# A change to a kernel

A Trainium2 kernel in Tile. Each change is traced through the code before it is run; then its result is given, and at the end why.

## The inputs

From the reference program:

~~~python
D_MODEL = 1024
BATCH = 1
SEQ = 2048
DEPTH = 1
DEC_BATCH = 8
DEC_SEQ = 16
PAST_LEN = 1024
CHUNK = 64
Q_BLOCK = 128
D_MIX = D_MODEL
SB_WIDTH = D_MIX // 2
SB_HEAD_DIM = 64
SB_HEADS = SB_WIDTH // SB_HEAD_DIM
HG_WIDTH = D_MIX - SB_WIDTH
HG_HEAD_DIM = 128
HG_HEADS = HG_WIDTH // HG_HEAD_DIM
SPLIT_WIDTHS = [SB_WIDTH] * 4 + [HG_WIDTH] * 4
D_IN = sum(SPLIT_WIDTHS)
DEEPNORM_ALPHA = (2 * DEPTH) ** 0.25
DEEPNORM_BETA = (8 * DEPTH) ** -0.25
LN_EPS = 1e-5
RMS_EPS = 1e-6
kernel_name = "stickbreak_hgrn2_deepnorm_stream_step"
_first_inputs = setup_inputs
_narrow_inputs = setup_inputs
~~~

The reference program's inputs, by name, type and shape:

~~~text
x_prompt: float32 [1, 2048, 1024]
x_sample: float32 [8, 16, 1024]
cache_k: float32 [1, 8, 8, 1024, 64]
cache_v: float32 [1, 8, 8, 1024, 64]
state_s: float32 [1, 8, 4, 128, 128]
w_in: float32 [1, 1024, 4096]
w_out: float32 [1, 1024, 1024]
lb_logits: float32 [2, 512]
hgrn_norm_g: float32 [1, 512]
ln_g: float32 [1, 1024]
ln_b: float32 [1, 1024]
~~~

## The kernel

This version passes the check below. Parts that the changes do not touch are left out, as marked.

~~~python
from contextlib import ExitStack
import numpy as np
import concourse.bass as bass
import concourse.tile as tile
from concourse import mybir
from concourse._compat import with_exitstack
F32 = mybir.dt.float32
F32R = mybir.dt.float32r
U8 = mybir.dt.uint8
AF = mybir.ActivationFunctionType
ALU = mybir.AluOpType
PSUM = bass.MemoryType.PSUM
DRAM = bass.MemoryType.DRAM
P = 128
DM = 1024
KT = DM // P
T = 2048
NB, TS = 8, 16
PAST = 1024
H, DH = 8, 64
HG, DG = 4, 128
ALPHA = 2.0 ** 0.25
LN_EPS = 1e-5
RMS_EPS = 1e-6
LEVELS = (1, 2, 4, 8, 16, 32, 64)
BLK = 32
EB = 2
PRE = 2
NL = LEVELS.index(BLK)
TW = 384
TX = T + P
CW = 512
PASSES = ((0, 4), (4, 6), (6, 8))
HRATE = 1.0
SRATE = 0.95
CRATE = 2
ORATE = 0.9
QA, KA, VA, GA, QH, FH, IH, GH = (512 * i for i in range(8))
def constants():
    i = np.arange(P)
    s, t = i[:, None], i[None, :]
    x = s ^ t
    lev = np.stack([(s < t) & (x >= m) & (x < 2 * m) for m in LEVELS[:NL]] + [s == t], 1)
    f = lambda a: np.ascontiguousarray(a, dtype=np.float32)
    c = {
        "ident": f(s == t),
        "ntri": f(np.where(t < s, 0.0, -2.0 ** 66)),
        "levels": f(lev),
        "tri16": f(np.arange(TS)[None, :] < (i % TS)[:, None]),
        "hmask": f((i // TS)[:, None] == np.arange(H)[None, :]),
    }
    return c
@with_exitstack
def stream_step_kernel(ctx: ExitStack, tc: tile.TileContext, x_prompt, x_sample, cache_k, cache_v, state_s,
                       w_in, w_out, lb_logits, hgrn_norm_g, ln_g, ln_b,
                       ident_d, ntri_d, levels_d, tri16_d, hmask_d,
                       y_prompt, y_sample, k_prompt, v_prompt, s_prompt, k_sample, v_sample, s_sample):
    nc = tc.nc
    ctx.enter_context(tc.manual_schedule())
    mm, act, dve, pool, dma = nc.tensor.matmul, nc.scalar, nc.vector, nc.gpsimd, nc.sync
    ALLOC = lambda name, bufs=1, **k: tc.tile_pool(name=name, bufs=bufs, **({} if "space" in k and k["space"] == DRAM
                                                                             else {"reuse_waits": "tile"}), **k)
    f32 = lambda ap: ap.bitcast(F32)
    cst = ctx.enter_context(ALLOC("cst"))
    scr = ctx.enter_context(ALLOC("scr", space=DRAM))
    ident = cst.tile([P, P], F32, name="ident")
    dma.dma_start(ident, ident_d)
    identr = cst.tile([P, P], F32R, name="identr")
    ntri = cst.tile([P, P], F32R, name="ntri")
    ones = cst.tile([P, P], F32R, name="ones")
    pool.memset(f32(ones), 1.0)
    lev = cst.tile([P, NL + 1, P], U8, name="lev")
    hmask = cst.tile([P, H], F32, name="hmask")
    qT_d = scr.tile([4, 2, P, TX], F32, name="qT_d")
    kT_d = scr.tile([4, 2, P, TX], F32, name="kT_d")
    gT_d = scr.tile([4, P, TX], F32, name="gT_d")
    ks_d = scr.tile([P, 512], F32, name="ks_d")
    vs_d = scr.tile([P, 512], F32, name="vs_d")
    v_d = scr.tile([TX, H, P], F32, name="v_d")
    mx_d = [scr.tile([P, TX], F32, name=f"mx_d{e}") for e in range(KT)]
    nhalf = cst.tile([P, 4], F32, name="nhalf")
    pool.memset(nhalf, -0.5)
    vecs = cst.tile([P, 12], F32, name="vecs")
    lb = cst.tile([P, HG], F32, name="lb")
    oml = cst.tile([P, HG], F32, name="oml")
    ng = vecs[:, 8:12]
    def copy(eng, dst, src):
        if eng is act:
            act.copy(dst, src)
        elif eng is pool:
            pool.tensor_scalar(dst, src, 1.0, None, ALU.mult)
        else:
            eng.tensor_copy(dst, src)
    def split(eng_hi, eng_lo, hi, lo, src):
        copy(eng_hi, hi, src)
        eng_lo.tensor_tensor(lo, src, f32(hi), ALU.subtract)
    late = []
    def defer(fn, n=2):
        late.append([n, fn])
    def tick():
        for d in late:
            d[0] -= 1
        while late and late[0][0] <= 0:
            late.pop(0)[1]()
    def rsqrt(dst, src, scale, eps):
        pool.tensor_scalar(dst, src, scale, eps, ALU.mult, ALU.add)
        pool.tensor_tensor(dst, dst, nhalf[:, :dst.shape[1]], ALU.pow)
    def bc(ap, n):
        return ap.unsqueeze(2).to_broadcast([ap.shape[0], ap.shape[1], n])
    LZ = 3
    LS = 2
    SB = 2 * LZ + 2
    PB = 4
    GO = 1
    jobs = [(h, g0, g1) for g0, g1 in PASSES for h in range(H)]
    units = []
    first = {}
    for job, (h, g0, g1) in enumerate(jobs):
        first[job] = len(units)
        for G in range(g0, g1):
            first.setdefault((h, G // 2), len(units))
            nk = (2 * G + 2) * P
            for lo in range((nk - 1) // CW * CW, -1, -CW):
                units.append((job, G, lo, min(lo + CW, nk), lo + CW >= nk, lo == 0))
    NU = len(units)
    NS = 90
    HOLD = 1
    MG = 1
    SH0 = pool
    SH1 = dve
    KE = pool
    WE = dve
    SE = dve
    Ks, Vs, Qs, Gs, Os, U = {}, {}, {}, {}, {}, {}
    todo = {}
    later, later2, later3 = [], [], []
    def at(step, fn):
        todo.setdefault(max(step, -LZ - 9), []).append(fn)
    def load_k(job, i):
        h, g0, g1 = jobs[job]
        c = (g1 - 1) // 4 - i
        if c < 0:
            return
        if i == 0:
            Ks[job] = (wn if job == 0 else stk).tile([P, T], F32R, name="kst", tag="kst" if job else "wh")
        p, o = h // 2, (h % 2) * DH
        cs = slice(c * 1024, min((c + 1) * 1024, g1 * 256))
        for r in range(2):
            dma.dma_start(f32(Ks[job])[r * DH:(r + 1) * DH, cs], kT_d[p][r, o:o + DH, cs])
    def load_v(job, i):
        h, g0, g1 = jobs[job]
        c = (g1 - 1) // 4 - i
        if c < 0:
            return
        if i == 0:
            Vs[job] = stk.tile([P, 16, P], F32R, name="vst", tag="vst")
        b0, b1 = c * 8, min((c + 1) * 8, g1 * 2)
        dma.dma_start(f32(Vs[job])[:, b0:b1], v_d[b0 * P:b1 * P, h, :].rearrange("(b p) c -> p b c", p=P))
    def load_q(h, g):
        p, o = h // 2, (h % 2) * DH
        if h == g == 0:
            Qs["pre"] = wn.tile([P, 2, 2, 512], F32R, name="qr", tag="wl")
        q = Qs["pre"][:, g] if h == 0 and g < 2 else qk.tile([P, 2, 512], F32R, name="qr", tag="qr")
        cs = slice(g * 512, (g + 1) * 512)
        for r in range(2):
            dma.dma_start(f32(q)[r * DH:(r + 1) * DH], qT_d[p][:, o:o + DH, cs].rearrange("a d t -> d a t"))
        Qs[(h, g)] = q
    hg_ctx, wn_ctx = ExitStack(), ExitStack()
    wn = wn_ctx.enter_context(ALLOC("wn", side="right"))
    with ExitStack() as ph:
        E = lambda *a, **k: ph.enter_context(ALLOC(*a, **k))
        R = lambda *a, **k: hg_ctx.enter_context(ALLOC(*a, side="right", **k))
        hp = R("hp", 2)
        hw = R("hw", 2)
        stp = R("stp")
        xt = E("xt")
        wp = E("wp", 2)
        xr = E("xr", 2)
        ev = E("ev", 2)
        st = [[stp.tile([P, P], F32, name=f"st{h}_{j}") for j in range(2)] for h in range(HG)]
        pp = E("pp", 2, space=PSUM)
        pt = R("pt", 2, space=PSUM)
        psc = R("psc", 2, space=PSUM)
        pho = R("pho", 2, space=PSUM)
        x_s = x_sample.rearrange("b t d -> (b t) d")
        TILES = {0: [(0, 384), (384, 384), (768, 384)], 1: [(0, 384), (384, 384), (768, 256)]}
        def tok0(half, t):
            return T if half == 0 and t >= 1024 else half * 1024 + t
        def spans(half, t0, n):
            if half == 0 and t0 + n > 1024:
                return [(0, t0, 1024 - t0), (1024 - t0, T, t0 + n - 1024)]
            return [(0, half * 1024 + t0, n)]
        A = [(KA, 0), (QA, 0), (VA, 0), (GA, 0), (VA, 2), (KA, 1), (QA, 1), (GA, 1),
             (KA, 2), (QA, 2), (GA, 2), (KA, 3), (QA, 3), (GA, 3)]
        order = []
        for half in range(2):
            a = list(A)
            take = [3, 3, 2, 6]
            for h in range(HG):
                if h % 2 == 0:
                    order.append((half, IH, h))
                order += [(half, sec, h) for sec in (FH, QH, GH)]
                order += [(half, *a.pop(0)) for _ in range(take[h])]
        wide = lambda sec: sec in (VA, IH)
        loads = []
        for i, (half, sec, j) in enumerate(order):
            for c in range(2 if wide(sec) else 1):
                loads.append((i, c))
        raws = {}
        nload = [0]
        def load_raw(upto):
            while nload[0] < len(loads) and nload[0] < upto:
                i, c = loads[nload[0]]
                half, sec, j = order[i]
                c0 = sec + j * P
                if wide(sec):
                    r = wp.tile([P, 4, 2 * P], F32, name="wr", tag="wr")
                    dma.dma_start(r, w_in[0][c * 512:(c + 1) * 512, c0:c0 + 2 * P].rearrange("(k p) c -> p k c", p=P))
                else:
                    r = wp.tile([P, KT, P], F32, name="wr", tag="wr")
                    dma.dma_start(r, w_in[0][:, c0:c0 + P].rearrange("(k p) c -> p k c", p=P))
                raws[(i, c)] = r
                nload[0] += 1
        wts = {}
        first_load = {}
        for n_, (i, c) in enumerate(loads):
            first_load.setdefault(i, n_)
        def split_w(i):
            if i >= len(order):
                return
            w = wide(order[i][1])
            m = 2 if w else 1
            hi = (wn if w else wp).tile([P, KT, m * P], F32R, name="wh", tag="wh", bufs=1 if w else 2)
            lo = (wn if w else wp).tile([P, KT, m * P], F32R, name="wl", tag="wl", bufs=1 if w else 2)
            for c in range(m):
# ... lines 236 to 238 left out
                for e in range(2):
                    ks, kr = slice(4 * c + n * e, 4 * c + n * e + n), slice(n * e, n * e + n)
                    split(act, dve if i == 0 and e else pool, hi[:, ks], lo[:, ks], r[:, kr])
            wts[i] = hi, lo
        xT = {}
        xraw = {}
        def load_x(half, b):
            if b >= (9 if half == 0 else 8) or (half, b) in xraw:
                return
            r = xr.tile([P, DM], F32, name=f"x{half}_{b}", tag="x")
            t = tok0(half, b * P)
            dma.dma_start(r, x_s if t == T else x_prompt[0, t:t + P, :])
            xraw[(half, b)] = r
        def prep_x(half, i):
            t0, n = TILES[half][i]
            xh = xt.tile([P, KT, TW], F32R, name="xh", tag=f"xh{i}")
            xl = xt.tile([P, KT, TW], F32R, name="xl", tag=f"xl{i}")
            xT[i] = xh, xl
            for b in range(t0 // P, (t0 + n) // P):
# ... lines 258 to 260 left out
                for k4 in range(2):
                    ps = pt.tile([P, 4, P], F32, name="xT", tag="pt")
                    for k in range(4):
                        c = (k4 * 4 + k) * P
                        nc.tensor.transpose(ps[:, k], r[:, c:c + P], ident)
                    o = b * P - t0
                    dst = lambda z: z[:, k4 * 4:k4 * 4 + 4, o:o + P]
                    split(act, dve, dst(xh), dst(xl), ps)
                    yield
        def pe_T(i, o, n, w):
            (wh, wl), (xh, xl) = w, xT[i]
            for k in range(KT):
                mm(o, wh[:, k], xh[:, k, :n], start=k == 0, stop=False)
                mm(o, wh[:, k], xl[:, k, :n], start=False, stop=False)
                mm(o, wl[:, k], xh[:, k, :n], start=False, stop=k == KT - 1)
                if k in (2, 5):
                    yield
        def pe_N(i, o, b, w):
            (wh, wl), (xh, xl) = w, xT[i]
            ts = slice(b * P, (b + 1) * P)
            for k in range(KT):
                mm(o, xh[:, k, ts], wh[:, k], start=k == 0, stop=False)
                mm(o, xh[:, k, ts], wl[:, k], start=False, stop=False)
                mm(o, xl[:, k, ts], wh[:, k], start=False, stop=k == KT - 1)
                if k == 3:
                    yield
        def silu_to(dst, o, n, scalar=None):
            sg = ev.tile([P, TW], F32, name="sg", tag="sg", bufs=1)
            act.activation(sg[:, :n], o, AF.Sigmoid)
            if scalar is None:
                dve.tensor_tensor(dst, o, sg[:, :n], ALU.mult)
            else:
                dve.scalar_tensor_tensor(dst, o, scalar, sg[:, :n], ALU.mult, ALU.mult)
        def evac_T(half, sec, j, i, o, n, hg):
            t0 = TILES[half][i][0]
            if sec == FH:
                f = hg["f"][:, t0:t0 + n]
                act.activation(f, o, AF.Sigmoid)
                dve.tensor_scalar(f, f, oml[:, j:j + 1], lb[:, j:j + 1], ALU.mult, ALU.add)
            elif sec == QH:
# ... lines 301 to 303 left out
            else:
                e = ev.tile([P, TW], F32, name="ev", tag="ev")
# ... lines 306 to 308 left out
                else:
                    e2 = ev.tile([P, 2, TW], F32R, name="e2", tag="e2", bufs=EB)
                    eh, el = e2[:, 0], e2[:, 1]
                    split(act, dve, eh[:, :n], el[:, :n], o)
                    d = (qT_d if sec == QA else kT_d)[j]
                    out = [(d[0], f32(eh)), (d[1], f32(el))]
                    if sec == KA:
                        act.copy(e[:, :n], o)
                for a, c, m in spans(half, t0, n):
                    for d, r in out:
# ... lines 319 to 321 left out
        def k_natural(half, j, t0, n, e):
            nb = n // P
            ps = pt.tile([P, 4, P], F32, name="kn", tag="pt")
            for b in range(nb):
                nc.tensor.transpose(ps[:, b], e[:, b * P:(b + 1) * P], ident)
            kn = ev.tile([P, 3, P], F32, name="kn", tag="kn")
            act.copy(kn[:, :nb], ps[:, :nb])
            defer(lambda: k_store(half, j, t0, n, kn))
        def k_store(half, j, t0, n, kn):
            for a, c, m in spans(half, t0, n):
                b0, bn = a // P, m // P
                if c == T:
                    dma.dma_start(ks_d[:, j * P:(j + 1) * P], kn[:, b0])
                    continue
                for hh in range(2):
                    dma.dma_start(k_prompt[0, 0, 2 * j + hh, c:c + m].rearrange("(b p) d -> p b d", p=P),
                                  kn[:, b0:b0 + bn, hh * DH:(hh + 1) * DH])
        def evac_N(half, sec, j, i, b, o, hg):
# ... lines 340 to 344 left out
            vt = ev.tile([P, 256], F32, name="vt", tag="kn")
            vs = ev.tile([P, 4, 2, DH], F32R, name="vs", tag="e2", bufs=EB)
            o4 = o.rearrange("t (h d) -> t h d", d=DH)
            if tok0(half, t) < T:
                split(act, dve, vs[:, :, 0], vs[:, :, 1], o4)
            act.copy(vt, o)
            defer(lambda: v_store(j, tok0(half, t), vt, vs))
        def v_store(j, r0, vt, vs):
            if r0 < T:
                dma.dma_start(v_d[r0:r0 + P, 2 * j:2 * j + 4], f32(vs).rearrange("t h a d -> t h (a d)"))
            v3 = vt.rearrange("t (h d) -> t h d", d=DH)
            if r0 == T:
                dma.dma_start(vs_d[:, j * P:j * P + 256], vt)
            if r0 < T:
                dma.dma_start(v_prompt[0, 0, 2 * j:2 * j + 4, r0:r0 + P].rearrange("h t d -> t h d"), v3)
        def hgrn(half, h, hg, t0, nch):
            n = nch * P
            smp = half == 0 and t0 + n > 1024
            npr = nch - 1 if smp else nch
            c0 = t0 // P
            q, f, g = (hg[a][:, t0:t0 + n] for a in "qfg")
            iv = lambda c: hg["i"][:, c0 + c]
            ch = lambda a, c: a[:, c * P:(c + 1) * P]
            if smp:
                s0 = xr.tile([P, NB, P], F32, name="s0", tag="x")
                dma.dma_start(s0, state_s[0, :, h].rearrange("b d e -> d b e"))
            kS = hw.tile([P, TW], F32, name="kS", tag="kS")[:, :n]
            dve.tensor_scalar(kS, f, -1.0, 1.0, ALU.mult, ALU.add)
            sc = hw.tile([P, 3, P], F32, name="sc", tag="sc")
            dp = hw.tile([P, TW], F32, name="dp", tag="kN")[:, :n]
            dh = hw.tile([P, TW], F32R, name="dh", tag="dh")[:, :n]
            dl = hw.tile([P, TW], F32R, name="dl", tag="dl")[:, :n]
# ... lines 377 to 380 left out
            def scores(k):
                ps = psc.tile([P, 4, P], F32, name="ps", tag="ps")
                for c in range(k):
                    mm(ps[:, c], ch(kS, c), ch(q, c), start=True, stop=True)
                return ps[:, :k]
            tot = f
            tot16 = None
            for li, m in enumerate(LEVELS):
                k = nch if m < TS else npr
                if m < BLK:
                    ps = scores(k)
                    dve.copy_predicated(sc[:, :k], lev[:, li:li + 1].to_broadcast([P, k, P]), ps)
                else:
                    ps = psc.tile([P, 4, P], F32, name="ps", tag="ps")
                    for s0_ in range(0, P, 2 * m):
                        for c in range(k):
                            mm(ps[s0_:s0_ + m, c, :m], kS[:, c * P + s0_:c * P + s0_ + m],
                               q[:, c * P + s0_ + m:c * P + s0_ + 2 * m], start=True, stop=True)
                    for s0_ in range(0, P, 2 * m):
                        dve.tensor_copy(sc[s0_:s0_ + m, :k, s0_ + m:s0_ + 2 * m], ps[s0_:s0_ + m, :k, :m])
                nn = k * P
                q4 = q[:, :nn].rearrange("p (b two m) -> p b two m", two=2, m=m)
                k4 = kS[:, :nn].rearrange("p (b two m) -> p b two m", two=2, m=m)
                t3 = tot[:, :nn // m].rearrange("p (b two) -> p b two", two=2)
                dve.tensor_tensor(q4[:, :, 1], q4[:, :, 1], bc(t3[:, :, 0], m), ALU.mult)
                dve.tensor_tensor(k4[:, :, 0], k4[:, :, 0], bc(t3[:, :, 1], m), ALU.mult)
                nt = hw.tile([P, TW // 2 // m], F32, name=f"tot{m}", tag=f"tot{m}")[:, :nn // (2 * m)]
                dve.tensor_tensor(nt, t3[:, :, 0], t3[:, :, 1], ALU.mult)
                tot = nt
                if m == 8:
                    tot16 = nt
                if m == 2:
                    copy(act, dh, dp)
                if m == 4:
                    pool.tensor_tensor(dl, dp, f32(dh), ALU.subtract)
                yield
            ps = psc.tile([P, 4, P], F32, name="ps", tag="ps")[:, :nch]
            mm(ps, ones, dh, start=True, stop=False)
            mm(ps, ones, dl, start=False, stop=True)
            dve.copy_predicated(sc[:, :nch], lev[:, NL:NL + 1].to_broadcast([P, nch, P]), ps)
            pk = pt.tile([P, 4, P], F32, name="pk", tag="pt")
            for c in range(nch):
                nc.tensor.transpose(pk[:, c], ch(kS, c), ident)
            kN = hw.tile([P, 3, P], F32, name="kN", tag="kN")
            act.copy(kN[:, :nch], pk[:, :nch])
            if smp:
                qz = xr.tile([P, NB, P], F32, name="qz", tag="x")
                pool.memset(qz, 0.0)
                for b in range(NB):
                    pool.tensor_copy(qz[:, b, b * TS:(b + 1) * TS], ch(q, npr)[:, b * TS:(b + 1) * TS])
            yield
            po = pho.tile([P, 4, P], F32, name="po", tag="po")
            pu = pt.tile([P, 4, P], F32, name="pu", tag="pt")
            for c in range(npr):
                mm(pu[:, c], kN[:, c], iv(c), start=True, stop=True)
            olds = []
            tmp = hw.tile([P, 2, P], F32, name="stt", tag="stt")
            cur = st[h][(c0 // 3 + half) % 2]
            for c in range(npr):
                olds.append(cur)
                new = tmp[:, c] if c < npr - 1 else st[h][(c0 // 3 + half + 1) % 2]
                if half == 0 and c0 + c == 0:
                    dve.tensor_copy(new, pu[:, c])
                else:
                    dve.scalar_tensor_tensor(new, cur, tot[:, c:c + 1], pu[:, c], ALU.mult, ALU.add)
                cur = new
            yield
            for c in range(npr):
                only = half == 0 and c0 + c == 0
                mm(po[:, c], sc[:, c], iv(c), start=True, stop=only)
                if not only:
                    mm(po[:, c], ch(q, c), olds[c], start=False, stop=True)
            if smp:
                c = npr
                mm(po[:, c], sc[:, c], iv(c), start=True, stop=False)
                for b in range(NB):
                    mm(po[:, c], qz[:, b], s0[:, b], start=False, stop=b == NB - 1)
            ms = hw.tile([P, 4], F32, name="ms", tag="ms")
            sq = hw.tile([P, P], F32, name="sq", tag="sq", bufs=1)
            for c in range(nch):
                act.activation(sq, po[:, c], AF.Square, accum_out=ms[:, c:c + 1])
            yield
            rs = hw.tile([P, 4], F32, name="rs", tag="rs")
            rsqrt(rs[:, :nch], ms[:, :nch], 1.0 / DG, RMS_EPS)
            yield
            on = hw.tile([P, 3, P], F32, name="on", tag="on", bufs=1)
            dve.tensor_tensor(on[:, :nch], po[:, :nch], bc(rs[:, :nch], P), ALU.mult)
            yield
            pq = pt.tile([P, 4, P], F32, name="pq", tag="pt")
            for c in range(nch):
                nc.tensor.transpose(pq[:, c], on[:, c], ident)
            mo = hw.tile([P, 3, P], F32, name="mo", tag="mo")
            dve.tensor_tensor(mo[:, :nch], pq[:, :nch], g.rearrange("p (c t) -> p c t", t=P), ALU.mult)
            mf = mo.rearrange("p c t -> p (c t)")
            for a, c, m in spans(half, t0, n):
                defer(lambda a=a, c=c, m=m: dma.dma_start(mx_d[4 + h][:, c:c + m], mf[:, a:a + m]), 2)
            if half == 1 and t0 + n == 1024:
                dma.dma_start(s_prompt[0, 0, h], st[h][(c0 // 3 + half + 1) % 2])
            if smp:
                yield
                iz = qz
                pool.tensor_tensor(iz, iv(npr).unsqueeze(1).to_broadcast([P, NB, P]), bc(hmask, P), ALU.mult)
                yield
                for b in range(NB):
                    if b % 4 == 0:
                        pb = psc.tile([P, 4, P], F32, name="pb", tag="ps")
                        mm(pb, kN[:, npr], iz[:, b:b + 4], start=True, stop=True)
                    o = npr * P // TS + b
                    dve.scalar_tensor_tensor(s0[:, b], s0[:, b], tot16[:, o:o + 1], pb[:, b % 4], ALU.mult, ALU.add)
                defer(lambda: dma.dma_start(s_sample[0, :, h].rearrange("b d e -> d b e"), s0), 2)
        def small():
            levf = xr.tile([P, NB, P], F32, name="levf", tag="x")[:, :NL + 1]
            dma.dma_start(levf, levels_d)
            dma.dma_start(hmask, hmask_d)
            vraw = cst.tile([12, P], F32, name="vraw")
            dma.dma_start(vraw[0:8, :], lb_logits.rearrange("r (h p) -> (r h) p", p=P))
            dma.dma_start(vraw[8:12, :], hgrn_norm_g[0].rearrange("(h p) -> h p", p=P))
            nt_raw = xr.tile([P, P], F32, name="nt_raw", tag="x")
            dma.dma_start(nt_raw, ntri_d)
            pool.tensor_copy(lev, levf)
            copy(pool, identr, ident)
            copy(pool, ntri, nt_raw)
            pv = pt.tile([P, 512], F32, name="pv", tag="pt")
            nc.tensor.transpose(pv[:, :12], vraw, ident[:12, :12])
            dve.tensor_copy(vecs, pv[:, :12])
            mx = cst.tile([P, HG], F32, name="lbmx")
            ee = cst.tile([P, 2, HG], F32, name="lbe")
            den = cst.tile([P, HG], F32, name="lbd")
            dve.tensor_tensor(mx, vecs[:, 0:4], vecs[:, 4:8], ALU.max)
            for r in range(2):
                dve.tensor_tensor(ee[:, r], vecs[:, 4 * r:4 * r + 4], mx, ALU.subtract)
            act.activation(ee, ee, AF.Exp)
            dve.tensor_tensor(den, ee[:, 0], ee[:, 1], ALU.add)
            dve.reciprocal(den, den)
            dve.tensor_tensor(lb, ee[:, 0], den, ALU.mult)
            dve.tensor_scalar(oml, lb, -1.0, 1.0, ALU.mult, ALU.add)
        chains = []
        credit = [0.0]
        def step_chain():
            if not chains:
                return False
            g = chains.pop(0)
            done = next(g[1], 0) == 0
            if not done:
                chains.insert(min(1, len(chains)), g)
            return True
        RATE = HRATE
        prep = []
        def run_prep(n):
            while prep and n:
                if next(prep[0], 0) == 0:
                    prep.pop(0)
                else:
                    n -= 1
        def weave(rate):
            tick()
            run_prep(1)
            credit[0] = min(credit[0] + rate, 2.0)
            while credit[0] >= 1.0 and step_chain():
                credit[0] -= 1.0
        def drain(upto):
            while any(c[0] <= upto for c in chains):
                step_chain()
                tick()
        def gen1(g):
            for _ in g:
                yield 1
        load_x(0, 0)
        load_raw(2)
        load_x(0, 1)
        pend = []
        prep.extend(gen1(prep_x(0, i)) for i in range(3))
        run_prep(2)
        split_w(0)
        run_prep(PRE)
        hgs = {}
        ihs = {}
        for i, (half, sec, j) in enumerate(order):
            hg = None
            if sec == IH:
                drain(4 * half + j - 2)
                for c in range(2):
                    ihs[j + c] = hp.tile([P, 9, P], F32, name="hi", tag="hi", bufs=3)
                hg = [ihs[j], ihs[j + 1]]
            elif sec in (FH, QH, GH):
                if sec == FH:
                    drain(4 * half + j - 2)
                    hgs[j] = {a: hp.tile([P, 3 * TW], F32, name=f"h{a}", tag=f"h{a}") for a in "qfg"}
# ... lines 569 to 573 left out
                load_k(0, 0)
                load_q(0, 0)
                load_q(0, 1)
            if last:
                drain(4 * half + 3)
                load_x(1, 0)
                load_x(1, 1)
            for ti, (t0, n) in enumerate(TILES[half]):
                if wide(sec):
                    for b in range(n // P):
                        ps = pp.tile([P, 512], F32, name="pj", tag="pj")
                        o = ps[:, :256]
                        for _ in pe_N(ti, o, b, w):
                            weave(RATE)
                        evac_N(half, sec, j, ti, b, o, hg)
                        weave(RATE)
                else:
                    ps = pp.tile([P, 512], F32, name="pj", tag="pj")
                    o = ps[:, :n]
                    for _ in pe_T(ti, o, n, w):
                        weave(RATE)
                    for a in pend:
                        k_natural(*a)
                    pend = []
                    kn = evac_T(half, sec, j, ti, o, n, hg)
                    if kn:
                        pend.append(kn)
                    weave(RATE)
                if ti == (i == 0):
                    split_w(i + 1)
                elif ti == 1 and i + 2 < len(order):
                    load_raw(first_load[i + 2] + 2)
                if last:
                    prep.append(gen1(prep_x(1, ti)))
            if i == 0:
                small()
            if sec == GH:
                for t0, n in TILES[half]:
                    chains.append((4 * half + j, gen1(hgrn(half, j, hg, t0, n // P))))
        for a in pend:
            k_natural(*a)
        for _ in range(4):
            tick()
    with ExitStack() as ph:
        E = lambda *a, **k: ph.enter_context(ALLOC(*a, **k))
        stk = E("stk", 2)
        qk = E("qk", 2)
        row = E("row", 2)
        fix = E("fix")
        wtp = E("wtp", 4)
        pz = E("pz", 2, space=PSUM)
        smp_ctx = ExitStack()
        skr = smp_ctx.enter_context(ALLOC("skr"))
        tri16 = fix.tile([P, TS], F32, name="tri16")
        dma.dma_start(tri16, tri16_d)
        NK = 4
        keeps = [fix.tile([P, CW + 1], F32, name=f"keep{i}") for i in range(NK)]
        for t in keeps:
            pool.memset(t[:, CW:CW + 1], 1.0)
        SC = DH ** -0.5
        cnt = [0]
        def new_keep(ks):
            cnt[0] += 1
            return ks[cnt[0] % len(ks)]
        def scan(kp, wd, carry, pr):
            kr = kp[:, CW - wd:CW + 1][:, ::-1]
            dve.tensor_tensor_scan(pr[:, CW - wd:CW + 1][:, ::-1], kr, kr, carry, ALU.mult, ALU.bypass)
        def load_g(h, g):
            gt = qk.tile([P, 512], F32, name="gt", tag="gt", bufs=3)
            for r in range(2):
                dma.dma_start(gt[r * DH:(r + 1) * DH],
                              gT_d[h // 2][(h % 2) * DH:(h % 2 + 1) * DH, g * 512:(g + 1) * 512])
            Gs[(h, g)] = gt
        for job, (h, g0, g1) in enumerate(jobs):
            n0 = first[job] - LZ
            for i in range(2):
                if job:
                    at(n0 - 5 + 2 * i, lambda j=job, i=i: load_k(j, i))
                at(n0 + i if job else -99, lambda j=job, i=i: load_v(j, i))
            for g in range(g0 // 2, g1 // 2):
                n1 = first[(h, g)] - LZ
                if job:
                    at(n1 - 4, lambda h=h, g=g: load_q(h, g))
                at(n1 + GO if job else -99, lambda h=h, g=g: load_g(h, g))
        def width(u, j):
            job, G, lo, hi, top, bot = units[u]
            h = jobs[job][0]
            return min(hi, (2 * G + j + 1) * P) - lo
        def z_part(u, j):
            if u >= NU:
                return
            job, G, lo, hi, top, bot = units[u]
            h = jobs[job][0]
            wd = width(u, j)
            z = pz.tile([P, CW], F32, name="z", tag="pz")
            q0 = (G % 2) * 256 + j * P
            q, k = Qs[(h, G // 2)], Ks[job]
            mm(z[:, :wd], q[:, 0, q0:q0 + P], k[:, lo:lo + wd], start=True, stop=False)
            mm(z[:, :wd], q[:, 1, q0:q0 + P], k[:, lo:lo + wd], start=False, stop=not top)
            if top:
                mm(z[:, wd - P:wd], identr, ntri, start=False, stop=True)
            s = row.tile([P, CW], F32, name="s", tag="s", bufs=SB)
            act.activation(s[:, :wd], z[:, :wd], AF.Sigmoid, scale=SC)
            kp = new_keep(keeps)
            if j == 0 or u >= NS:
                act.activation(kp[:, CW - wd:CW], z[:, :wd], AF.Sigmoid, scale=-SC)
            else:
                later.append(lambda: KE.tensor_scalar(kp[:, CW - wd:CW], s[:, :wd], -1.0, 1.0, ALU.mult, ALU.add))
            U[(u, j)] = [s, kp]
        def s_part(u, j):
            if u >= NU or u < 0:
                return
            job, G, lo, hi, top, bot = units[u]
            h = jobs[job][0]
            wd = width(u, j)
            s, kp = U[(u, j)]
            pr = row.tile([P, CW + 1], F32, name="pr", tag="pr", bufs=PB)
            scan(kp, wd, 1.0 if top else U[(u - 1, j)][1], pr)
            pool.tensor_tensor(s[:, :wd], s[:, :wd], pr[:, CW - wd + 1:CW + 1], ALU.mult)
            U[(u, j)] = [s, pr[:, CW - wd:CW - wd + 1]]
        pend_c = []
        hold = [0]
        def t_part(u, i):
# ... lines 697 to 704 left out
            pt_ = pw.tile([P, 512], F32, name="wt", tag="pw")
            th = wtp.tile([P, 512], F32R, name="wh", tag="wh")
            tl = wtp.tile([P, 512], F32R, name="wl", tag="wl")
            cols = [(0, 0), (0, 1), (1, 1)] if diag else [(0, 0), (0, 1), (1, 0), (1, 1)]
            for x, (ii, j) in enumerate(cols):
                c = (kb + ii) * P - lo
                nc.tensor.transpose(pt_[:, x * P:(x + 1) * P], U[(u, j)][0][:, c:c + P], ident)
            nw = len(cols) * P
            copy(act, th[:, :nw], pt_[:, :nw])
            later.append(lambda: dve.tensor_tensor(tl[:, :nw], pt_[:, :nw], f32(th[:, :nw]), ALU.subtract))
            def c_part():
                if diag:
                    Os[(h, G)] = pa.tile([P, 512], F32, name="po", tag="po")
                o = Os[(h, G)][:, :256]
                v = Vs[job]
                for ii in range(2):
                    q = slice(P if diag and ii == 1 else 0, 256)
                    x = slice(256 * ii, 256 * ii + q.stop - q.start)
                    mm(o[:, q], v[:, kb + ii], th[:, x], start=diag and ii == 0, stop=False)
                    mm(o[:, q], v[:, kb + ii], tl[:, x], start=False, stop=kb == 0 and ii == 1)
                if kb == 0:
                    return (h, G)
            pend_c.append(c_part)
        def flush_c():
            r = pend_c.pop(0)() if pend_c else None
            if r:
                finish(*r)
                hold[0] = HOLD
        def finish(h, G):
            po = Os.pop((h, G))
            gt = Gs[(h, G // 2)]
            g0 = (G % 2) * 256
            mg = qk.tile([P, 256], F32, name="mg", tag="mg")
            gate = lambda: dve.tensor_tensor(mg, po[:, :256], gt[:, g0:g0 + 256], ALU.mult)
            t1 = qk.tile([DH, 256], F32, name="t1", tag="t1")
            mo = qk.tile([DH, 256], F32, name="mo", tag="mo", bufs=3)
            if MG:
                later.append(gate)
                later2.append(lambda: act.copy(t1, mg[DH:P]))
                later3.append(lambda: pool.tensor_tensor(mo, mg[0:DH], t1, ALU.add))
            else:
                gate()
                later.append(lambda: act.copy(t1, mg[DH:P]))
                later2.append(lambda: pool.tensor_tensor(mo, mg[0:DH], t1, ALU.add))
            r = (h % 2) * DH
            def store():
                dma.dma_start(mx_d[h // 2][r:r + DH, G * 256:(G + 1) * 256], mo)
                done.add((h, G))
            defer(store, 4 + MG)
        def sample_init():
            for r, (q, k) in enumerate(((qsh, ksh), (qsl, ksl))):
                dma.dma_start(f32(q), qT_d[:, r, :, T:].rearrange("a p t -> p a t"))
                dma.dma_start(f32(k), kT_d[:, r, :, T:].rearrange("a p t -> p a t"))
            dma.dma_start(vs, vs_d)
            dma.dma_start(gs, gT_d[:, :, T:].rearrange("a p t -> p a t"))
            for t in qbd:
                pool.memset(f32(t), 0.0)
            yield
        kraws, vraws = {}, {}
        def load_ks(b, c):
            if b >= NB:
                return
            t = skr.tile([P, 4, H, DH], F32, name="kr", tag="kr", bufs=2)
            dma.dma_start(t, cache_k[0, b, :, c * CW:(c + 1) * CW].rearrange("h (p j) d -> p j h d", j=4))
            kraws[(b, c)] = t
        def load_vs(b, c, jh):
            t = sk.tile([P, H, 2, DH], F32, name="vr", tag="vr", bufs=2)
            dma.dma_start(t, cache_v[0, b, :, c * CW:(c + 1) * CW].rearrange(
                "h (p j) d -> p h j d", j=4)[:, :, 2 * jh:2 * jh + 2])
            vraws[(b, c, jh)] = t
        rows = {}
        Q = lambda t, p: t[:, p * P:(p + 1) * P]
        def sample_k(b, c):
            qh_, ql_ = qbd
            cs = slice(b * TS, (b + 1) * TS)
            if c == 1:
                blk = lambda t, a: t[a * DH:(a + 1) * DH, a * TS:a * TS + 640].rearrange(
                    "p (x y) -> p x y", y=160)[:, :, :TS]
                for a in range(2):
                    copy(act, blk(qh_, a), qsh[a * DH:(a + 1) * DH, :, cs])
                    copy(dve, blk(ql_, a), qsl[a * DH:(a + 1) * DH, :, cs])
                sn = sk.tile([P, P], F32, name="sn", tag="sn")
                pool.memset(sn, 0.0)
            load_ks(*((b, 0) if c == 1 else (b + 1, 1)))
            kr = kraws.pop((b, c))
            def z_add(p, kh, kl):
                mm(zs, Q(qh_, p), kh, start=p == 0, stop=False)
                mm(zs, Q(qh_, p), kl, start=False, stop=False)
                mm(zs, Q(ql_, p), kh, start=False, stop=p == 3)
            ks_ = []
            for p in range(4):
                pk = px.tile([P, 4, P], F32, name="pk", tag="px")
                for j in range(4):
                    nc.tensor.transpose(pk[:, j], kr[:, j, 2 * p:2 * p + 2].rearrange("p h d -> p (h d)"), ident)
                kh = sk.tile([P, 4, P], F32R, name="kh", tag="kh", bufs=4)
                kl = sk.tile([P, 4, P], F32R, name="kl", tag="kl", bufs=4)
                act.copy(kh, pk)
                later.append(lambda pk=pk, kh=kh, kl=kl: dve.tensor_tensor(kl, pk, f32(kh), ALU.subtract))
                ks_.append((p, kh, kl))
                yield
            yield
            zs = px.tile([P, 4, P], F32, name="zs", tag="px")
# ... lines 807 to 810 left out
            s = sk.tile([P, CW], F32, name="ss", tag="ss", bufs=2)
            act.activation(s.rearrange("q (p j) -> q p j", j=4), zs.rearrange("q j p -> q p j"),
                           AF.Sigmoid, scale=SC)
            rows[(b, c)] = s
            yield
            if c == 1:
                zn = px.tile([P, 512], F32, name="zn", tag="px")[:, :TS]
                for p in range(4):
                    mm(zn, Q(qh_, p), ksh[:, p, cs], start=p == 0, stop=False)
                    mm(zn, Q(qh_, p), ksl[:, p, cs], start=False, stop=False)
                    mm(zn, Q(ql_, p), ksh[:, p, cs], start=False, stop=p == 3)
                act.activation(sn[:, cs], zn, AF.Sigmoid, scale=SC)
                pool.tensor_tensor(sn[:, cs], sn[:, cs], tri16, ALU.mult)
                rows[b] = sn
            yield
        def row_keep(s, wd, name):
            kp = skeeps[name]
            SE.tensor_scalar(kp[:, CW - wd:CW], s, -1.0, 1.0, ALU.mult, ALU.add)
            return kp
        def row_scan(kp, wd, carry):
            pr = sk.tile([P, CW + 1], F32, name="spr", tag="spr", bufs=2)
            scan(kp, wd, carry, pr)
            return pr
        def w_t(w, nj):
            pt_ = px.tile([P, 4, P], F32, name="swt", tag="px")
            for j in range(nj):
                nc.tensor.transpose(pt_[:, j], w[:, j], ident)
            wt_ = sk.tile([P, 4, P], F32, name="swT", tag="swT", bufs=2)
            copy(act, wt_[:, :nj], pt_[:, :nj])
            return wt_
        so = {}
        def sample_r(b, c):
# ... lines 843 to 849 left out
            if c == 1:
                pn = row_scan(kn, P, 1.0)
                rows["carry"] = pn[:, CW - P:CW - P + 1]
                wn = sk.tile([P, 1, P], F32, name="swn", tag="swn")
# ... lines 854 to 859 left out
            w = sk.tile([P, 4, P], F32, name="sw", tag="sw", bufs=2)
# ... lines 861 to 864 left out
        def sample_v(b, c):
# ... lines 866 to 871 left out
            if c == 1:
                so[b] = ps1.tile([P, 512], F32, name="so", tag="so")
# ... lines 874 to 883 left out
        def sample_o(b):
            om = sk.tile([P, 4, P], F32, name="om", tag="om")
            act.copy(om, so.pop(b).rearrange("q (p c) -> q p c", c=P))
            yield
            yield
            pse = px.tile([P, 4, P], F32, name="pse", tag="px")
            for p in range(4):
                nc.tensor.transpose(pse[:, p], om[:, p], ident)
            def gate():
                for a in range(2):
                    for p in range(4):
                        r, q = slice(a * DH, (a + 1) * DH), (2 * p + a) * TS
                        dve.tensor_tensor(ms_[r, p, b * TS:(b + 1) * TS], pse[r, p, q:q + TS],
                                          gs[r, p, b * TS:(b + 1) * TS], ALU.mult)
# ... lines 898 to 919 left out
        def run_later():
            now = later[:]
            later[:], later2[:], later3[:] = later2[:], later3[:], []
            for fn in now:
                fn()
# ... lines 925 to 948 left out
        def last_chains():
            while step_chain():
                yield
# ... lines 952 to 955 left out
        for _ in range(4):
# ... lines 957 to 963 left out
        qsh = sk.tile([P, 4, P], F32R, name="qsh")
        qsl = sk.tile([P, 4, P], F32R, name="qsl")
        gs = sk.tile([P, 4, P], F32, name="gs")
        ksh = sk.tile([P, 4, P], F32R, name="ksh")
        ksl = sk.tile([P, 4, P], F32R, name="ksl")
        vs = sk.tile([P, 512], F32, name="vs")
        ms_ = sk.tile([P, 4, P], F32, name="ms_")
        skeeps = [sk.tile([P, CW + 1], F32, name="skp0"), sk.tile([P, CW + 1], F32, name="skp1")]
        for t in skeeps:
            pool.memset(t[:, CW:], 1.0)
        QW = 4 * 160 + 32
        qbd = [sk.tile([P, QW], F32R, name=f"qbd{i}") for i in range(2)]
        at(first[1], wn_ctx.close)
        def new_rows(h):
            for src, dst in ((ks_d, k_sample), (vs_d, v_sample)):
                dma.dma_start(dst[0, :, h], src[:, h * DH:(h + 1) * DH].rearrange("(b t) d -> b t d", t=TS))
# ... lines 980 to 984 left out
        for _ in guest:
# ... lines 986 to 991 left out
        woh = wo.tile([P, KT, DM], F32R, name="woh")
        wol = wo.tile([P, KT, DM], F32R, name="wol")
        lng = wo.tile([P, DM], F32, name="lng")
        lnb = wo.tile([P, DM], F32, name="lnb")
        xs_f = x_sample.rearrange("b t d -> (b t) d")
        ysf = y_sample.rearrange("b t d -> (b t) d")
        L = {}
        def load_wo():
            for e in range(KT):
                r = io.tile([P, DM], F32, name="wor", tag="xr", bufs=3)
                dma.dma_start(r, w_out[0, e * P:(e + 1) * P, :])
                yield
                split(act, dve if e % 2 else pool, woh[:, e], wol[:, e], r)
                yield
            dma.dma_start(lng, ln_g.to_broadcast([P, DM]))
            dma.dma_start(lnb, ln_b.to_broadcast([P, DM]))
        BLKS = [16] + list(range(16))
        def ready(k):
            return BLKS[k] == 16 or all((h, BLKS[k] // 2) in done for h in range(H))
        def out_load(k):
            if k >= len(BLKS) or k in L or not ready(k):
                return
            blk = BLKS[k]
            ms = []
            for hf in range(2):
                m = pools[0].tile([P, 4, P], F32, name="mt", tag=f"mt{hf}")
                for e in range(4):
                    dma.dma_start(m[:, e], mx_d[4 * hf + e][:, blk * P:(blk + 1) * P])
                ms.append(m)
            L[k] = {"m": ms}
        def out_x(k):
            if k not in L or "x" in L[k]:
                return
            blk = BLKS[k]
            x = pools[1].tile([P, DM], F32, name="xr", tag="xr", bufs=3)
            dma.dma_start(x, xs_f if blk == 16 else x_prompt[0, blk * P:(blk + 1) * P, :])
            L[k]["x"] = x
        def out_split(k, hf):
            if k not in L or hf in L[k]:
                return
            mh = pools[0].tile([P, 4, P], F32R, name="mh", tag=f"mh{hf}")
            ml = pools[0].tile([P, 4, P], F32R, name="ml", tag=f"ml{hf}")
            split(act, pool, mh, ml, L[k]["m"][hf])
            L[k][hf] = mh, ml
        def out_proj():
            yield from load_wo()
            for k, blk in enumerate(BLKS):
# ... lines 1039 to 1052 left out
                bs = io.tile([P, 2, 6], F32, name="bs", tag="bs")
                for c in range(2):
                    cs = slice(c * 512, (c + 1) * 512)
                    ps = px.tile([P, 512], F32, name="py", tag="px")
# ... lines 1057 to 1077 left out
        def run_tail():
            if tails:
                tails.pop(0)()
        def add_x(x, bs, c, cs, ps):
            dve.scalar_tensor_tensor(x[:, cs], x[:, cs], ALPHA, ps, ALU.mult, ALU.add)
            dve.bn_stats(bs[:, c], x[:, cs])
        def norm(blk, x, bs):
            mv = io.tile([P, 2], F32, name="mv", tag="mv")
            rd = io.tile([P, 1], F32, name="rd", tag="rd")
            def stats():
                dve.bn_aggr(mv, bs)
                rsqrt(rd, mv[:, 1:2], 1.0, LN_EPS)
            def center(cs, eng):
                if eng is dve:
                    dve.scalar_tensor_tensor(x[:, cs], x[:, cs], mv[:, 0:1], lng[:, cs], ALU.subtract, ALU.mult)
                else:
                    dve.tensor_scalar(x[:, cs], x[:, cs], mv[:, 0:1], rd, ALU.subtract, ALU.mult)
                    pool.tensor_tensor(x[:, cs], x[:, cs], lng[:, cs], ALU.mult)
            def shift(cs, eng):
                if eng is dve:
                    dve.scalar_tensor_tensor(x[:, cs], x[:, cs], rd, lnb[:, cs], ALU.mult, ALU.add)
                else:
                    pool.tensor_tensor(x[:, cs], x[:, cs], lnb[:, cs], ALU.add)
            def store(cs):
                dma.dma_start(ysf[:, cs] if blk == 16 else y_prompt[0, blk * P:(blk + 1) * P, cs], x[:, cs])
# ... lines 1103 to 1106 left out
            def both():
                shift(h0, SH0)
                shift(h1, SH1)
# ... lines 1110 to 1120 left out
        for _ in range(4):
            tick()
        for _ in guest:
            run_later()
_INS = ["x_prompt", "x_sample", "cache_k", "cache_v", "state_s", "w_in", "w_out", "lb_logits", "hgrn_norm_g",
        "ln_g", "ln_b"]
_OUTS = [(1, T, DM), (NB, TS, DM), (1, 1, H, T, DH), (1, 1, H, T, DH), (1, 1, HG, DG, DG),
         (1, NB, H, TS, DH), (1, NB, H, TS, DH), (1, NB, HG, DG, DG)]
def kernel(**inputs):
    import concourse.bacc as bacc
# ... lines 1131 to 1133 left out
    for name, a in [(n, np.ascontiguousarray(inputs[n])) for n in _INS] + list(constants().items()):
        arrays[f"in_{name}"] = a
        args.append(nc.dram_tensor(f"in_{name}", a.shape, mybir.dt.from_np(a.dtype), kind="ExternalInput").ap())
    for i, shape in enumerate(_OUTS):
        args.append(nc.dram_tensor(f"out_{i}", shape, F32, kind="ExternalOutput").ap())
# ... lines 1139 to 1143 left out
~~~

## The check

Each version is built for the chip and then run in the instruction-level simulator with its race detector on. The run must end, and the outputs must be finite and agree with the reference within bounds. A version can fail by a data race, a semaphore race, a deadlock, NaN or inf, wrong values, a read of memory that it has not written, or a refusal by the build. The simulator fills memory that was never written with NaN and refuses most reads of bytes that still belong to an earlier tile. Tile gives a tile its slot at its first write; tiles of one tag take their slots in the order in which the code first writes them, while other ready work may be reordered; a deadlock over slots is found when the kernel is built. The race detector takes semaphore waits and drains, with what follows from them, as order. Queue order serves between TensorE's matmuls and transposes, except in the row-tile case below; on another engine it does not order a compute instruction's write after an earlier compute instruction's read, whatever the distance. It also counts as data races, when nothing orders them, two engines on one PSUM bank and 32-partition quadrant, reads included; two matmuls from different row tiles of one tiling mode into one bank and quadrant; and two Pool instructions in which different Q7 cores both read or both write the same 16 partitions, the cores being counted from each operand's start partition. A wait on an engine's compute instruction covers its earlier compute instructions. Most reads of SBUF or PSUM bytes last written under another tensor's name are refused, padding included.

## Change 1, to the kernel above

~~~diff
--- before.py
+++ after.py
@@ -65,8 +65,6 @@
     scr = ctx.enter_context(ALLOC("scr", space=DRAM))
     ident = cst.tile([P, P], F32, name="ident")
     dma.dma_start(ident, ident_d)
-    identr = cst.tile([P, P], F32R, name="identr")
-    ntri = cst.tile([P, P], F32R, name="ntri")
     ones = cst.tile([P, P], F32R, name="ones")
     pool.memset(f32(ones), 1.0)
     lev = cst.tile([P, NL + 1, P], U8, name="lev")
@@ -177,7 +175,7 @@
         wp = E("wp", 2)
         xr = E("xr", 2)
         ev = E("ev", 2)
-        st = [[stp.tile([P, P], F32, name=f"st{h}_{j}") for j in range(2)] for h in range(HG)]
+        st = [[stp.tile([P, P], F32, name=f"st{h}_{j}") for j in range(3)] for h in range(HG)]
         pp = E("pp", 2, space=PSUM)
         pt = R("pt", 2, space=PSUM)
         psc = R("psc", 2, space=PSUM)
@@ -435,10 +433,10 @@
                 mm(pu[:, c], kN[:, c], iv(c), start=True, stop=True)
             olds = []
             tmp = hw.tile([P, 2, P], F32, name="stt", tag="stt")
-            cur = st[h][(c0 // 3 + half) % 2]
+            cur = st[h][(c0 // 3 + 3 * half) % 3]
             for c in range(npr):
                 olds.append(cur)
-                new = tmp[:, c] if c < npr - 1 else st[h][(c0 // 3 + half + 1) % 2]
+                new = tmp[:, c] if c < npr - 1 else st[h][(c0 // 3 + 3 * half + 1) % 3]
                 if half == 0 and c0 + c == 0:
                     dve.tensor_copy(new, pu[:, c])
                 else:
@@ -456,14 +454,13 @@
                 for b in range(NB):
                     mm(po[:, c], qz[:, b], s0[:, b], start=False, stop=b == NB - 1)
             ms = hw.tile([P, 4], F32, name="ms", tag="ms")
-            sq = hw.tile([P, P], F32, name="sq", tag="sq", bufs=1)
+            on = hw.tile([P, 3, P], F32, name="on", tag="on", bufs=1)
             for c in range(nch):
-                act.activation(sq, po[:, c], AF.Square, accum_out=ms[:, c:c + 1])
+                act.activation(on[:, c], po[:, c], AF.Square, accum_out=ms[:, c:c + 1])
             yield
             rs = hw.tile([P, 4], F32, name="rs", tag="rs")
             rsqrt(rs[:, :nch], ms[:, :nch], 1.0 / DG, RMS_EPS)
             yield
-            on = hw.tile([P, 3, P], F32, name="on", tag="on", bufs=1)
             dve.tensor_tensor(on[:, :nch], po[:, :nch], bc(rs[:, :nch], P), ALU.mult)
             yield
             pq = pt.tile([P, 4, P], F32, name="pq", tag="pt")
@@ -475,7 +472,7 @@
             for a, c, m in spans(half, t0, n):
                 defer(lambda a=a, c=c, m=m: dma.dma_start(mx_d[4 + h][:, c:c + m], mf[:, a:a + m]), 2)
             if half == 1 and t0 + n == 1024:
-                dma.dma_start(s_prompt[0, 0, h], st[h][(c0 // 3 + half + 1) % 2])
+                dma.dma_start(s_prompt[0, 0, h], st[h][(c0 // 3 + 3 * half + 1) % 3])
             if smp:
                 yield
                 iz = qz
@@ -492,14 +489,10 @@
             levf = xr.tile([P, NB, P], F32, name="levf", tag="x")[:, :NL + 1]
             dma.dma_start(levf, levels_d)
             dma.dma_start(hmask, hmask_d)
-            vraw = cst.tile([12, P], F32, name="vraw")
+            vraw = xr.tile([12, P], F32, name="vraw", tag="x")
             dma.dma_start(vraw[0:8, :], lb_logits.rearrange("r (h p) -> (r h) p", p=P))
             dma.dma_start(vraw[8:12, :], hgrn_norm_g[0].rearrange("(h p) -> h p", p=P))
-            nt_raw = xr.tile([P, P], F32, name="nt_raw", tag="x")
-            dma.dma_start(nt_raw, ntri_d)
             pool.tensor_copy(lev, levf)
-            copy(pool, identr, ident)
-            copy(pool, ntri, nt_raw)
             pv = pt.tile([P, 512], F32, name="pv", tag="pt")
             nc.tensor.transpose(pv[:, :12], vraw, ident[:12, :12])
             dve.tensor_copy(vecs, pv[:, :12])
@@ -626,6 +619,10 @@
         skr = smp_ctx.enter_context(ALLOC("skr"))
         tri16 = fix.tile([P, TS], F32, name="tri16")
         dma.dma_start(tri16, tri16_d)
+        identr = fix.tile([P, P], F32R, name="identr")
+        ntri = fix.tile([P, P], F32R, name="ntri")
+        dma.dma_start(f32(identr), ident_d)
+        dma.dma_start(f32(ntri), ntri_d)
         NK = 4
         keeps = [fix.tile([P, CW + 1], F32, name=f"keep{i}") for i in range(NK)]
         for t in keeps:
~~~

### Trace

**Step 1. The hunks in order.**
- `identr` and `ntri` leave `cst` (512 B each per partition).
- `st` grows from 2 to 3 tiles per head in `stp` (+2048 B).
- The `cur`/`new` indices go from modulo 2 to modulo 3, with `3 * half`.
- Tag `sq` (bufs=1) goes; the Square now writes `on[:, c]`, tag `on`, bufs=1, and the `on` tile is made earlier.
- The index of the `s_prompt` store changes to match.
- `vraw` moves from `cst` to `xr` tag `x`; `nt_raw` and three Pool copies go.
- `identr` and `ntri` appear in `fix`, loaded by DMA through `f32(...)`.

**Step 2. State rotation.** `c0` takes 0, 3, 6. In half 0 cur/new are 0/1, 1/2, 2/0. In half 1 `(0+3)%3` gives 0, so cur/new are 0/1, 1/2, 2/0 again. The last new index, `(2+3+1)%3`, is 0, and the store reads 0. The first chunk of half 0 uses `tensor_copy` and skips `olds`, so the unwritten `st[h][0]` is not read. Index 2 is written before the third chain reads it. Closed by `new = ... st[h][(c0 // 3 + 3 * half + 1) % 3]`.

**Step 3. Who writes `identr` and `ntri`?** The readers are `mm(z[:, wd - P:wd], identr, ntri, ...)` in `z_part`, in the second block. The two DMAs write the whole 128×128 under those names before that. The values 0, 1 and -2^66 survive any F32R rounding, and `Ks` and `Qs` are filled through the same kind of `f32` view. PE and DMA both reach SBUF. Closed.

**Step 4. `vraw` in tag `x`.** The tag previously gave `levf` then `nt_raw`; it now gives `levf` then `vraw`, two tiles for two slots as before. Rows 0:8 and 8:12 are written and `transpose(pv[:, :12], vraw, ident[:12, :12])` reads just those 12. The next tile of the slot waits for that transpose. Nothing in `small()` makes a third `x` tile. Closed.

**Step 5. Space.** First block: cst -1536, stp +2048, hw -512, sum 0.

In the second block the right-hand pools can still be live beside the left ones. In bytes:
- cst 2080, wn 16384, hp 41472 (27648 + 13824), stp 6144.
- hw 25280: two slots of 11872, plus `on` 1536.
- stk 32768, qk 21504, row 24704, fix 9408, wtp 16384, skr 16384.

The sum is 212512. The Trainium skill's SBUF page gives about 208 KiB usable, about 212,800, so about 300 B remain. Pools opened in the left-out lines cannot be added. The printed sum fits.

**Step 6. The earlier first write of `on`: can two chains want its one slot?** `step_chain` does `chains.pop(0)` and `chains.insert(min(1, len(chains)), g)`, so the first two chains alternate. Head 0 appends A (t0=0), B (384) and C (768) to an empty list, and A and B run in lockstep.

Steps of one chain by printed yields: 7 levels, step 8 the diagonal and `kN`, 9 `pu` and the state, 10 `po` and the squares, 11 `rs`, 12 the DVE write of `on`, 13 the `pq` transposes, the last read of `on`.

The emitted order is therefore A10, B10, A11, B11, A12, B12, A13. Old code: `on` is first written in step 12, so B12 on DVE waits for A13 on PE, only one step later, and ACT is free meanwhile. New code: the first write is in step 10 on ACT. B10's `act.activation(on[:, c], ...)` needs the slot held by A's `on`, which A13 frees. `sq` was never read, so the old B10 had only A's earlier squares before it.

**Step 7. What stands between B10 and A13?** `weave` runs about one chain step per call at `HRATE = 1.0`. Credit has climbed to 2.0 before chains exist, so the first weave takes two steps. After GH of head 0 the order is KA, QA, VA. KA and QA have three weaves for each of three tiles, 18 in all. With two steps at weave 1, steps 18 and 19 of the list fall at weaves 17 and 18; A10 is the 19th step, so it is at weave 18, and B10 at weave 19.

Weave 19 is the one inside `pe_N` of VA block 0. Then comes `evac_N` of block 0, weave 20 (A11), weave 21 in block 1 (B11), `evac_N` of block 1, weave 22 (A12).

`evac_N` for VA prints `split(act, dve, vs[:, :, 0], vs[:, :, 1], o4)`: an ACT copy, then a DVE subtract that reads it. Its first lines are left out, but the split is in view and `tok0 < T` holds for block 0.

**Step 8. Follow the waits.**
- ACT: B10's square waits for A's slot; behind it is the copy of the `vs` split.
- DVE: the split's subtract waits for that copy; behind it is A12, the write of `on` for A.
- PE: A13's transposes wait for A12.
- The slot is freed by A13.

That is a ring: ACT B10, PE A13, DVE A12, DVE subtract, ACT copy, ACT B10. The Trainium skill's PSUM page states that the ScalarE and VectorE queues are strict FIFO, so neither queue can pass its blocked head.

**Step 9. Does it hang on that exact weave count?** A shift of a weave, or an unseen yield, changes nothing essential. B10 and A12 are three weaves apart, and a projection tile has at most three weaves (two for `pe_N`), so an evacuation always lies between. FH has sigmoid then `dve.tensor_scalar`; KA and QA have `split(act, dve, ...)`. Inside `drain` no evacuation intervenes, but head 0's chains begin under `weave`.

**Step 10. Could the scheduler move ready ACT work ahead of B10?** `ctx.enter_context(tc.manual_schedule())` suggests that each engine keeps the written order, in which case the ring stands. If ready work may pass the blocked square, the evacuation runs first and the ring opens. The printed lines do not settle this.

**Step 11. Is the reuse of `on` otherwise sound?** Within one chain, the DVE write follows the ACT squares through `rs` and `ms`, and Tile tracks the same-tile overwrite. The values are squares, then fully overwritten for `:nch`. No wrong value follows.

**Step 12. Weighing.** Rotation, constants, `vraw` and space close. The fault is the one-slot tag `on`, now claimed on ACT two steps earlier by a lockstep chain while A's last read lies behind DVE work that needs ACT. It would be met for head 0 and found over slots at the build. The forecast is a deadlock, with reordering by the scheduler as the way to a pass.

Verdict before the run: it deadlocks (chance of passing: 20 in 100).

### Result

The version deadlocked.

~~~text
DeadlockException: Deadlock detected!
Tile on_1349 (needed by I-1350, InstActivation from kernel.py::459) is waiting for a slot of tag 'on' (without tag= or offset=, a tile's tag is its name) of pool 'hw' (bufs=1); all of that tag's slots are held by on_1323.
Tile pj_1415 (needed by I-1416, InstMatmult from kernel.py::280) is waiting for a slot of tag 'pj' (without tag= or offset=, a tile's tag is its name) of pool 'pp' (bufs=2); all of that tag's slots are held by pj_1327, pj_1373.
If the tiles on a line above must be live at the same time, raise bufs= for their tag or give some of them another tag.
  line 1136, in kernel: with tile.TileContext(nc) as tc:
~~~

## Trying a fix

Steps 6 to 8 found it. `on_1349` is B's tile, wanted by the square at line 459; `on_1323` is A's, the only slot of `on`. `pj_1415`, wanted by `pe_N` at line 280, waits behind the evacuations holding `pj_1327` and `pj_1373`. The squares need other scratch.

~~~diff
--- before.py
+++ after.py
@@ -455,11 +455,11 @@
                     mm(po[:, c], qz[:, b], s0[:, b], start=False, stop=b == NB - 1)
             ms = hw.tile([P, 4], F32, name="ms", tag="ms")
-            on = hw.tile([P, 3, P], F32, name="on", tag="on", bufs=1)
             for c in range(nch):
-                act.activation(on[:, c], po[:, c], AF.Square, accum_out=ms[:, c:c + 1])
+                act.activation(ch(kS, c), po[:, c], AF.Square, accum_out=ms[:, c:c + 1])
             yield
             rs = hw.tile([P, 4], F32, name="rs", tag="rs")
             rsqrt(rs[:, :nch], ms[:, :nch], 1.0 / DG, RMS_EPS)
             yield
+            on = hw.tile([P, 3, P], F32, name="on", tag="on", bufs=1)
             dve.tensor_tensor(on[:, :nch], po[:, :nch], bc(rs[:, :nch], P), ALU.mult)
             yield
~~~

The squares land in `kS`, last read by the `pk` transposes and already owned by each chain, so they claim no slot. `on` is again first written on DVE, as in the passing kernel. `kS` has two slots, and a third chain starts only after one ends, so holding it until the squares is harmless. No bytes are added, whereas a second `on` slot needs 1536 against about 300 spare. The moved constants, `vraw` and unseen pools remain the risk. Chance of passing: 88 in 100.

The patched version was refused by the build.

~~~text
DOES NOT COMPILE: [INTERNAL_ERROR] [NCC_INLA001] Unhandled exception with message: === BIR verification failed ===
Reason: Instruction output is consumed by FP32r matmult I-10373 but is not rounded to FP32r
Instruction: I-10351
Opcode: DMACopy
Instruction Source: (DMACopy: I-10351)Source Kernel "kernel:"File "kernel.py",line 625
Output index: 0
Argument AP:
Access Pattern: [[128,128],[1,128]]
Offset: 0
Memory Location: {ntri_10349}@SB<0,98144>(128x512)#Internal DebugInfo: <ntri_10349||[128, 128]>
[cut]
~~~

### A second try, on top of the first

The first fault is gone: the version now passes slot scheduling, and a second one it hid shows. The build refuses `I-10351`, the DMA at line 625 into `ntri_10349`, because FP32r matmul `I-10373` consumes it unrounded; the message is then cut. The change replaced `copy(pool, ntri, nt_raw)` by `dma.dma_start(f32(ntri), ntri_d)`, and `identr` likewise. Step 3 argued from exact values, but the build asks for a rounding producer. Its comparison with `Ks` misleads: `Ks` is filled from the DRAM scratch `kT_d`, not from a kernel input. The readers meet both tiles in `mm(z[:, wd - P:wd], identr, ntri, ...)`, so both get an engine copy. `ident` is still resident. `ntri_d` needs F32 staging, and a new 512 B tile would exceed the roughly 300 B left by step 5, so a slot of tag `s` serves.

~~~diff
--- before.py
+++ after.py
@@ -622,6 +622,8 @@
         identr = fix.tile([P, P], F32R, name="identr")
         ntri = fix.tile([P, P], F32R, name="ntri")
-        dma.dma_start(f32(identr), ident_d)
-        dma.dma_start(f32(ntri), ntri_d)
+        nt_raw = row.tile([P, P], F32, name="nt_raw", tag="s", bufs=SB)
+        dma.dma_start(nt_raw, ntri_d)
+        copy(pool, identr, ident)
+        copy(pool, ntri, nt_raw)
         NK = 4
         keeps = [fix.tile([P, CW + 1], F32, name=f"keep{i}") for i in range(NK)]
~~~

Both F32R tiles again come from the Pool copies that the passing kernel used. The staging tile takes one of the eight `s` slots, 512 of its 2048 B, so the total does not grow. Its release needs only its DMA and a Pool copy, both written before any `z_part`, so no ring over slots forms. What remains is the rotated state, `vraw` and the simulator's checks, which the refused build has not reached; the trace closes the first two. Chance of passing: 88 in 100.

The patched version passed the check.

The run confirms both repairs for the check: the ring over `on` is gone and the build accepts the rounded constants. The patched version was not run on a chip. The patch cures both faults. It gives up loading `identr` and `ntri` without Pool copies, and each chain holds its `kS` slot until the squares. The message named only `ntri`; whether `identr` needed its copy, no run tested alone.

## Why change 1 failed

The slot rule decides the deadlock: a tile takes its slot at its first write, and the one slot of a tag comes free only after the last use of the tile that holds it. Before the change, the squares went to `sq`, which nothing read, and `on` was first written by the DVE multiply. The evacuations of the tiles before it then came ahead of the waiting write, and the first chain's transposes came before the next `pj` tile was needed, so the slot could be freed.

The second rule comes from the build: what an FP32r matmul consumes must have been rounded to FP32r, tiles filled by `memset`, like `ones`, or from DRAM scratch, like `Ks`, apart. A plain DMA of an F32 constant from a kernel input does not count, even where every value would survive the rounding. The last write may still be a DMA: `Ks` and `Qs` are filled by DMA in the passing kernel. Why the build accepts them, no message says. The passing kernel's Pool copies into the F32R tiles met this rule.

On a chip. The build stops while the instructions are being ordered, so no program exists and nothing reaches a chip.

The trace in hindsight. Steps 6 to 8 decided the first fault. Recounted by the printed yields, A10 at weave 18, B10 at 19 and A12 at 22 hold.

Step 1 miscounts: the diff removes two Pool copies, those into `identr` and `ntri`, not three; `pool.tensor_copy(lev, levf)` stays.

Step 2 is false in saying that the first chunk "skips `olds`": `olds.append(cur)` always runs; `if not only` skips the matmul that would read it.

Step 3 closed too early, and step 12 repeated it: exact values and an `f32` view like that of `Ks` do not meet the build's rounding rule.

Step 8's ring stands but leaves out the link that the message names: both `pj` slots held, with I-1416 ahead of the transposes.

The first result settles step 10: ready work did not open the ring. Step 7's chain count had left-out `hgrn` lines under it; step 5's sum recounts but omits unseen pools.

To carry over. When a scratch write is redirected into a one-slot tag, so that its first write moves to an earlier step or another engine, check with the real interleaving whether a second chain claims the slot before the first chain's last read, and what evacuations and PSUM slots queue behind that claim. When a copy into an F32R tile is replaced by a DMA from a kernel input, check that the build still takes what feeds the matmul as rounded to FP32r.
